# A change to a kernel

A Trainium2 kernel in raw Bass. Each change is traced through the code before it is run; then its result is given, and at the end why.

## The inputs

From the reference program:

~~~python
D_MODEL = 1024
BATCH = 1
SEQ = 128
DEPTH = 2
DEC_BATCH = 1
DEC_SEQ = 512
PAST_LEN = 128
GRID_W = 64
N_EVEN = (DEPTH + 1) // 2
N_ODD = DEPTH // 2
EPS = 1e-6
Q_BLOCK = 128
ROPE_BASE = 10000.0
B_HEADS = 8
B_KV_HEADS = 2
B_HEAD_DIM = 64
A_HEADS = 4
A_QK_DIM = 64
A_V_DIM = 128
A_CHUNK = 64
EVEN_IN = B_HEADS * B_HEAD_DIM + 2 * B_KV_HEADS * B_HEAD_DIM + A_HEADS * (2 * A_QK_DIM + 2 * A_V_DIM) + 4 * A_HEADS
EVEN_MIX = B_HEADS * B_HEAD_DIM + A_HEADS * A_V_DIM
C_HEADS = 8
C_Q_LORA = 384
C_KV_LORA = 256
C_NOPE = 64
C_ROPE = 32
C_V = 64
D_RNN = 512
RG_BLOCKS = 8
RG_BW = D_RNN // RG_BLOCKS
RG_C = 8.0
CONV_W = 4
CONV_LEFT = 2
ODD_IN = C_Q_LORA + C_KV_LORA + C_ROPE + 2 * D_RNN
ODD_MIX = C_HEADS * C_V + D_RNN
N_EXPERTS = 16
EXPERT_FF = 512
EC_CAPACITY = 2
kernel_name = 'hybrid_diffusion_prefix_step'
~~~

The reference program's inputs, by name, type and shape:

~~~text
x_prompt: float32 [1, 128, 1024]
x_sample: float32 [1, 512, 1024]
state_mlstm_C: float32 [1, 1, 2, 4, 64, 128]
state_mlstm_n: float32 [1, 1, 2, 4, 64]
state_mlstm_m: float32 [1, 1, 2, 4]
cache_gqa_k: float32 [1, 1, 128, 2, 64]
cache_gqa_v: float32 [1, 1, 128, 2, 64]
cache_mla_ckv: float32 [1, 1, 128, 256]
cache_mla_krope: float32 [1, 1, 128, 32]
state_rglru_h: float32 [1, 1, 2, 512]
c: float32 [1, 1024]
c_ctx: float32 [1024]
norm1_w: float32 [2, 1024]
norm2_w: float32 [2, 1024]
final_norm_w: float32 [1024]
ada_w: float32 [2, 1024, 6144]
ada_b: float32 [2, 6144]
ev_w_in: float32 [1, 1024, 2320]
ev_w_out: float32 [1, 1024, 1024]
gqa_q_norm: float32 [1, 64]
gqa_k_norm: float32 [1, 64]
mlstm_gate_b: float32 [1, 16]
mlstm_norm_w: float32 [1, 512]
od_w_in: float32 [1, 1024, 1696]
od_w_out: float32 [1, 1024, 1024]
mla_q_norm: float32 [1, 384]
mla_kv_norm: float32 [1, 256]
mla_w_uq: float32 [1, 384, 768]
mla_w_ukv: float32 [1, 256, 1024]
rg_conv_w: float32 [1, 4, 512]
rg_conv_b: float32 [1, 512]
rg_wa: float32 [1, 2, 8, 64, 64]
rg_ba: float32 [1, 2, 512]
rg_wx: float32 [1, 2, 8, 64, 64]
rg_bx: float32 [1, 2, 512]
rg_lambda: float32 [1, 2, 512]
router_w: float32 [2, 1024, 16]
exp_w_gate: float32 [2, 16, 1024, 512]
exp_w_up: float32 [2, 16, 1024, 512]
exp_w_down: float32 [2, 16, 512, 1024]
~~~

## The kernel

This version passes the check below. Parts that the changes do not touch are left out, as marked.

~~~python
import itertools
import math
from contextlib import ExitStack
import concourse.bass as bass
from concourse import mybir
F32 = mybir.dt.float32
F32R = mybir.dt.float32r
U32 = mybir.dt.uint32
I32 = mybir.dt.int32
BF16 = mybir.dt.bfloat16
ALU = mybir.AluOpType
ACT = mybir.ActivationFunctionType
AX = mybir.AxisListType
P = 128
D = 1024
KD = D // P
NS, NP = 512, 128
NT = NS + NP
TILES = NT // P
ST = NS // P
PT = ST
EPS = 1e-6
BH, BKV, BD = 8, 2, 64
AH, AQ, AV = 4, 64, 128
# ... lines 25 to 32 left out
CH, CQL, CKVL, CNOPE, CROPE, CV = 8, 384, 256, 64, 32, 64
CQK = CNOPE + CROPE
# ... lines 35 to 41 left out
class Steps:
    def __init__(self, eng, sem):
        self.eng, self.sem, self.n = eng, sem, 0
    def __call__(self, ins):
        self.n += 1
        ins.then_inc(self.sem, 1)
        return self.n
    def wait(self):
        self.eng.wait_ge(self.sem, self.n)
    def link(self, ins):
        self(ins)
        self.wait()
class Carve:
    def __init__(self, ap, at=0):
        self.ap, self.at = ap, at
    def __call__(self, *dims):
        n = 1
        for d in dims:
            n *= d
        assert self.at + n <= self.ap.shape[1], (self.at, n, self.ap.shape)
        a = self.ap[:, self.at:self.at + n]
        self.at += n
        if len(dims) == 1:
            return a
        names = "abcde"[:len(dims)]
        spec = "p (" + " ".join(names) + ") -> p " + " ".join(names)
        return a.rearrange(spec, **{k: v for k, v in zip(names[1:], dims[1:])})
def build(nc, A, O):
    ctx = ExitStack()
    with ctx:
# ... lines 72 to 86 left out
        def dram(name, shape):
            return nc.dram_tensor(name, shape, F32, kind="Internal").ap()
        x_rows = dram("x_rows", [NT, D])
        xm_rows = dram("xm_rows", [NT, D])
        mod_rows = dram("mod_rows", [2, 2, 6 * D])
        ring = sb("ring", [P, 6, 4096])
        xT = sb("xT", [P, KD, NT])
        xr = sb("xr", [P, TILES, D])
# ... lines 95 to 97 left out
        hold = sb("hold", [P, 2, D])
        psum = ctx.enter_context(nc.psum_tensor("psum", [P, 8, 512], F32))
# ... lines 100 to 102 left out
        ringf = ring[:, :, :].rearrange("p a b -> p (a b)")
        projf = proj[:, :, :].rearrange("p a b -> p (a b)")
        ring_r, xT_r, xr_r = rounded("ring", 6 * 4096), rounded("xT", KD * NT), rounded("xr", TILES * D)
# ... lines 106 to 124 left out
        def load_bias(sp, c, loaded):
            l, j = CHUNKS[c]
            for g in range(GRP):
                at = j * 2048 + g * 512
                sp.dma_start(modrow[32 * g:32 * g + 2, c % 2, :], A["ada_b"][l:l + 1, at:at + 512].to_broadcast([2, 512])).then_inc(loaded, 16)
        def chunk_rows(dve, own, c, banks):
            for g in range(GRP):
                q = slice(32 * g, 32 * g + 2)
                own(dve.tensor_tensor(modrow[q, c % 2, :], psum[q, banks[c % 2], :], modrow[q, c % 2, :], ALU.add))
            own.wait()
        def store_chunk(sp, c, stored):
            l, j = CHUNKS[c]
            for g in range(GRP):
                at = j * 2048 + g * 512
                sp.dma_start(mod_rows[l, :, at:at + 512], modrow[32 * g:32 * g + 2, c % 2, :]).then_inc(stored, 16)
# ... lines 140 to 142 left out
        xTl = xr_r.rearrange("p (t k c) -> p t k c", t=TILES, k=KD)
        GR = 52
        def cube(x, at, n):
            return x[:, at:at + KD * n].rearrange("p (k n) -> p k n", k=KD)
        def front_weight(i):
            c, n = FRONT_CUTS[i]
            raw_at = 2 * (i % 2) * 4096
            return cube(ringf, raw_at, n), cube(ring_r, raw_at + 4096, n), cube(ring_r, raw_at, n), A["ev_w_in"][0, :, c:c + n].rearrange("(k p) n -> p k n", p=P)
        R4 = Carve(ringf, 4 * 4096)
        gates = R4(8, P)
        g_f, g_i, g_b, g_a, g_m, g_w1, g_en, g_wk = (gates[:, i, :] for i in range(8))
        rhs = R4(2, 5)
        S8 = R4(5)
        mn8 = R4(1)
        mp52, nme, tmp5, tmp10, decw = R4(1), R4(1), R4(5), R4(10), R4(10)
        ZEROED = slice(4 * 4096, R4.at)
        nm_r = ring_r[:, R4.at:R4.at + P]
        R4(P)
# ... lines 161 to 166 stand in the diff
        XM = Carve(xm[:, :, :].rearrange("p a b -> p (a b)"))
        tabs, wqk, kc = XM(ST, 2, BD), XM(2, BD), XM(P)
        cols, dec = XM(4, GR), XM(2, 10)
        gtab = XM(8 + 5 + 10 + GR + GR)
        onehot_dh, onehot_step, onehot_dt, pick_raw, spread = (gtab[:, a:b] for a, b in ((0, 8), (8, 13), (13, 23), (23, 75), (75, 127)))
        selpair = XM(2, P)
# ... lines 173 to 179 stand in the diff
        carry = R2(2, 2, AV + 1)
        carryp = R2(2, 2, AV + 1)
        masks = R2(2, P)
        num_w = R2(512)
        identb = nc.alloc_sbuf_tensor_at("ml_ident", [P, P], BF16, offset=place["ring"] + 4 * R2.at)
        maskb = nc.alloc_sbuf_tensor_at("ml_masks", [P, 2, P], BF16, offset=place["ring"] + 4 * (R2.at + 64))
        assert R2.at + 64 + 128 <= 4 * 4096
        def col(kind, d, t, h=0, n=1):
            at = 32 * d + AH * t + h
            return cols[:, kind, at:at + n]
        def values_of(t, lo=0, n=AH):
            return proj[:, t, C_VA + 129 * lo:C_VA + 129 * (lo + n)].rearrange("p (h e) -> p h e", e=AV + 1)
        def front():
            s = {n: sem("f0_" + n) for n in ("consts", "cin", "silu", "fixed", "ada", "row_act", "row_dve", "modT", "modcol", "recip", "diag", "tmp", "tmpa", "xhigh",
                                             "gb", "ssq", "root", "own", "mown", "turned", "mm", "act", "dve",
                                             "used", "rows", "stored0", "stored1", "bias0", "bias1", "xlow", "whigh", "wlow", "zero", "m0", "tabs", "late", "ones",
                                             "gT", "gL", "gB", "rhs", "e8", "S", "mp", "gM", "gE", "decw", "cT", "cols", "pick", "bits",
                                             "sq", "hsum", "hroot", "normed", "kcache", "rot", "roped", "group", "g_act", "g_dve", "half", "out", "aown", "down")}
# ... lines 198 to 203 left out
            junk = turned_q.rearrange("p a b -> p (a b)")[:, 0:D]
            diag = roped.rearrange("p a b -> p (a b)")[:, 0:2 * P].rearrange("p (a c) -> p a c", a=2)
# ... lines 206 to 251 left out
            def heads(x):
                return x.rearrange("p (h d) -> p h d", d=BD)
            with nc.Block("front") as block:
                @block.sync
                def _(sp):
# ... lines 257 to 275 left out
                    sp.dma_start(c_rows[0:KD, :], A["c"].rearrange("a (k p) -> (a k) p", p=P)).then_inc(s["consts"], 16)
                    sp.dma_start(c_rows[KD:2 * KD, :], A["c_ctx"].rearrange("(k p) -> k p", p=P)).then_inc(s["consts"], 16)
                    sp.dma_start(c_rows[2 * KD:3 * KD, :], A["norm1_w"][0].rearrange("(k p) -> k p", p=P)).then_inc(s["consts"], 16)
                    sp.dma_start(c_rows[3 * KD:5 * KD, :], A["ada_b"][0, 0:2 * D].rearrange("(k p) -> k p", p=P)).then_inc(s["consts"], 16)
                    sp.dma_start(ident[:, :], A["ident"]).then_inc(s["consts"], 16)
                    for k in range(KD):
                        sp.dma_start(first_buf[k], piece_source(0, k)).then_inc(s_ada[k], 16)
                    for t in range(TILES):
                        sp.dma_start(xr[:, t, :], A["x_sample"][0, t * P:(t + 1) * P, :] if t < ST else A["x_prompt"][0]).then_inc(x_in[t], 16)
                        if t in (0, 4):
                            sp.dma_start(weights[t // 4][0], weights[t // 4][3]).then_inc(w_in[t // 4], 16)
                    sp.dma_start(gate_b, A["mlstm_gate_b"].to_broadcast([P, 16])).then_inc(s["gb"], 16)
                    sp.wait_ge(s["zero"], 1)
                    with nc.allow_non_contiguous_dma(reason="8 words"):
                        sp.dma_start(S8[0:8, 0:1], A["state_mlstm_m"][0, 0].rearrange("d (h e) -> (d h) e", e=1)).then_inc(s["m0"], 16)
# ... lines 291 to 323 left out
                def _(pe):
# ... lines 325 to 342 left out
                    def turn(n):
                        pe.wait_ge(s["diag"], n + 1)
                        if n >= 2:
                            pe.wait_ge(s["tmp"], n - 1)
# ... lines 347 to 351 left out
                        mm.then_inc(s["turned"], 1)
# ... lines 353 to 360 left out
                    def piece(n):
                        c, k = pieces[n]
                        pe.wait_ge(s_p[n % NMOD], 16 * (n // NMOD + 1))
                        if n == 0:
                            pe.wait_ge(s["tmp"], ST)
# ... lines 366 to 436 left out
                def _(act):
# ... lines 438 to 490 left out
                    for what, n in plan:
# ... lines 492 to 498 left out
                        elif what == "apply":
# ... lines 500 to 504 left out
                            for k in range(4, KD):
                                ins = act.activation(xm[:, n % 2, k * P:(k + 1) * P], bank(5 + 2 * (n % 2))[:, (k - 4) * P:(k - 3) * P], ACT.Identity,
                                                     scale=modcol[:, 1, k, c:c + 1], bias=modcol[:, 0, k, c:c + 1])
                            ins.then_inc(s["tmpa"], 1)
                            act.wait_ge(s["tmp"], n + 1)
# ... lines 510 to 517 left out
                        elif what == "norm_a":
                            act.wait_ge(s["act"], act_done(2 * TILES + n))
                            act.wait_ge(s["dve"], dve_done(2 * TILES + n))
                            if n >= 2:
                                act.wait_ge(s["roped"], n - 1)
                            act.activation(roped[:, n % 2, :], proj[:, n, 0:640], ACT.Square).then_inc(s["sq"], 1)
                            act.wait_ge(s["hsum"], n + 1)
                            act.activation(hroot[:, 10 * n:10 * n + 10], hsum[:, 10 * n:10 * n + 10], ACT.Sqrt, scale=1.0 / BD, bias=EPS).then_inc(s["hroot"], 1)
# ... lines 526 to 528 left out
                def _(dve):
                    own = Steps(dve, s["own"])
                    mown = Steps(dve, s["mown"])
                    def apply(t):
                        dve.wait_ge(s["turned"], t + 1)
# ... lines 534 to 538 left out
                        ins.then_inc(s["tmp"], 1)
                        dve.wait_ge(s["xhigh"], t + 1)
                        dve.tensor_tensor(xTl[:, t], xm[:, t % 2, :].rearrange("p (k c) -> p k c", k=KD), xTh[:, :, t * P:(t + 1) * P], ALU.subtract).then_inc(s["xlow"], 1)
# ... lines 542 to 552 left out
                    def weights_low(i):
                        raw, high, low = weights[i][0:3]
                        for k in range(0, KD, 2):
                            dve.wait_ge(s["whigh"], 4 * i + k // 2 + 1)
                            dve.tensor_tensor(low[:, k:k + 2, :], raw[:, k:k + 2, :], high[:, k:k + 2, :], ALU.subtract).then_inc(s["wlow"], 1)
# ... lines 558 to 574 left out
                    def gate(step):
                        both = ((slice(0, 20), P - 1), (slice(32, GR), 0))
                        if step == 1:
                            dve.wait_ge(s["zero"], 1)
# ... lines 579 to 608 left out
                        elif step == 3:
# ... lines 610 to 618 left out
                            dve.wait_ge(s["zero"], 2)
# ... lines 620 to 646 left out
                    def norm_c(t):
# ... lines 648 to 653 left out
                        dve.sem_inc(s["roped"], 1)
                    def group(g):
                        what, t = groups[g]
                        b = 4 + g % 2
                        if what == "kc":
                            dve.wait_ge(s["group"], g + 1)
                            own(dve.tensor_copy(kT[0][0:64, 0:P], psum[0:64, b, 0:P]))
                            dve.tensor_copy(kT[1][64:P, 0:P], psum[64:P, b, 0:P]).then_inc(s["g_dve"], 1)
                        elif what == "kmq":
                            dve.wait_ge(s["group"], g + 1)
                            own(dve.tensor_copy(kT[0][0:64, (t + 1) * P:(t + 2) * P], psum[0:64, b, 0:P]))
                            dve.tensor_copy(kT[1][64:P, (t + 1) * P:(t + 2) * P], psum[64:P, b, 0:P]).then_inc(s["g_dve"], 1)
# ... lines 666 to 668 left out
                    for what, n in plan:
# ... lines 670 to 674 left out
                        elif what == "xs":
                            dve.wait_ge(s["root"], n + 1)
                            dve.reciprocal(rstd[:, n:n + 1], rstd[:, n:n + 1]).then_inc(s["recip"], 1)
                            if n >= 2:
                                dve.wait_ge(s["turned"], n - 1)
# ... lines 680 to 691 left out
                        elif what == "norm_a":
                            dve.wait_ge(s["sq"], n + 1)
                            dve.tensor_reduce(hsum[:, 10 * n:10 * n + 10], heads(roped[:, n % 2, :]), AX.X, ALU.add).then_inc(s["hsum"], 1)
# ... lines 695 to 707 left out
                def _(pool):
                    pool.memset(ringf[:, ZEROED], 0.0).then_inc(s["zero"], 1)
                    pool.memset(nm_r.bitcast(F32), 0.0).then_inc(s["zero"], 1)
# ... lines 711 to 715 left out
                    for t in range(ST):
                        pool.wait_ge(s["normed"], t + 1)
                        if t >= 2:
                            pool.wait_ge(s["roped"], t - 1)
                        x = proj[:, t, 0:640].rearrange("p (h a u i) -> p h a u i", a=2, u=2, i=16)
                        o = turned_q[:, t % 2, :].rearrange("p (h a u i) -> p h a u i", a=2, u=2, i=16)
                        sn = tabs[:, t, 1, :].rearrange("p (a u i) -> p a u i", a=2, u=2)
# ... lines 723 to 740 stand in the diff
            KW = s2(4, AH, AQ)
            QW = s2(2, AH * AQ)
            mq1 = s2(2, 2, NS)
            sq = s2(512)
# ... lines 745 to 759 left out
            with nc.Block("mlstm") as block:
                @block.gpsimd
                def _(pool):
                    for n, (d, i) in enumerate(steps):
                        t = turn_of(d, i)
                        if n >= 2:
                            pool.wait_ge(s["qt"], n - 1)
                        pool.tensor_tensor(QW[:, n % 2, :].rearrange("p (h d) -> p h d", d=AQ), proj[:, t, C_QA:C_QA + AH * AQ].rearrange("p (h d) -> p h d", d=AQ),
# ... lines 768 to 773 stand in the diff
                        d, i = sums[u]
                        t = tile_of(d, i)
                        pe.wait_ge(s["kw"], u + 1)
                        if u >= 4:
# ... lines 778 to 790 left out
                    def bounds(i, d):
# ... lines 792 to 794 left out
                        pe.matmul(bank(2 + d).rearrange("p (i n) -> p i n", i=4), identb[:, :], maskb[:, d, :].unsqueeze(1).to_broadcast([P, 4, P]),
                                  start=True, stop=False, skip_group_check=True)
                        for n in range(4):
                            r, j = n // 2, n % 2
                            mm = pe.matmul(psum[:, 2 + d, n * P:(n + 1) * P], pick[0:64 + GR, 32 * d + AH * t + 2 * j + r:32 * d + AH * t + 2 * j + r + 1].to_broadcast([64 + GR, P]), nm_r[0:64 + GR, :],
# ... lines 800 to 824 left out
                    def turn(n):
                        t = order[n]
                        pe.wait_ge(s["ready"], n + 1)
                        if n >= 4:
                            pe.wait_ge(s["copied"], n - 3)
                        for k in range(4):
                            mm = pe.transpose(bank(n % 4)[:, k * P:(k + 1) * P], HA[:, t, k * P:(k + 1) * P], ident[:, :])
                        mm.then_inc(s["turned"], 1)
# ... lines 833 to 839 left out
                    for i, t in enumerate(order):
# ... lines 841 to 851 left out
                        if i:
                            pe.wait_ge(s["both"], i)
# ... lines 854 to 858 left out
                def _(act):
# ... lines 860 to 875 left out
                    def squares(i):
                        act.wait_ge(s["both"], i + 1)
# ... lines 878 to 889 left out
                    for i in range(TILES):
                        if i + 1 < TILES:
                            exponent(i + 1, 0)
                        if i == TILES - 1:
                            act.wait_ge(s["sq"], i)
                            act.activation(rs[:, 0:4 * i], ssq[:, 0:4 * i], ACT.Sqrt, scale=1.0 / AV, bias=EPS).then_inc(s["root"], 1)
# ... lines 896 to 900 left out
                    act.activation(rs[:, 4 * TILES - 4:4 * TILES], ssq[:, 4 * TILES - 4:4 * TILES], ACT.Sqrt, scale=1.0 / AV, bias=EPS).then_inc(s["last_root"], 1)
                    for n, t in enumerate(order):
                        act.wait_ge(s["turned"], n + 1)
                        act.activation(xT[:, 4:8, t * P:(t + 1) * P], bank(n % 4).rearrange("p (k c) -> p k c", k=4), ACT.Copy).then_inc(s["copied"], 1)
                @block.vector
                def _(dve):
                    own = Steps(dve, s["own"])
                    def weigh_keys(u):
# ... lines 909 to 912 left out
                        dve.tensor_tensor(KW[:, u % 4], proj[:, t, C_KA:C_KA + AH * AQ].rearrange("p (h d) -> p h d", d=AQ),
                                          col(3, d, t, 0, AH).unsqueeze(2).to_broadcast([P, AH, AQ]), ALU.mult).then_inc(s["kw"], 1)
# ... lines 915 to 945 left out
                    def backward(i):
# ... lines 947 to 955 left out
                        ins.then_inc(s["both"], 1)
# ... lines 957 to 962 left out
                    def gated(n):
# ... lines 964 to 968 left out
                        ins.then_inc(s["ready"], 1)
# ... lines 970 to 987 left out
                    dve.wait_ge(s["last_root"], 1)
# ... lines 989 to 991 left out
                def _(sp):
                    sp.wait_ge(s["carry"], len(sums))
                    for d in range(2):
                        for r in range(2):
                            sp.dma_start(O[2][0, 0, d, r::2].rearrange("j d e -> d j e"), carryp[r * 64:r * 64 + 64, d, :, 0:AV]).then_inc(s["h"], 16)
                            with nc.allow_non_contiguous_dma(reason="words"):
                                sp.dma_start(O[3][0, 0, d, r::2].rearrange("j (d e) -> d j e", e=1), carryp[r * 64:r * 64 + 64, d, :, AV:AV + 1]).then_inc(s["h"], 16)
# ... lines 999 to 1005 stand in the diff
            Pb = tmp(NB, NT)
            mx, nb, rsum, rr = (small[:, 300 + 8 * i:300 + 8 * i + NB] for i in range(4))
            units = [(h, t) for h in range(heads) for t in range(TILES)]
            wide = [t < ST for _, t in units]
            N = len(units)
            NSL = len(slots)
            HALF = NT // 2
# ... lines 1013 to 1019 stand in the diff
                return u % TILES == 3
            def wait_rows(eng, u):
                before = (u + TILES - 4) // TILES
                if by_act(u):
                    eng.wait_ge(s["na"], before + 1)
                else:
                    eng.wait_ge(s["n"], u - before + 1)
            with nc.Block(name) as block:
# ... lines 1028 to 1034 stand in the diff
                        h, t = units[u]
                        wait_rows(pe, u)
                        if u >= 1:
                            pe.wait_ge(s["c0"], u)
                        for j in range(TILES if wide[u] else 1):
                            mm = pe.transpose(psum[:, 4 + j // 4, (j % 4) * P:(j % 4 + 1) * P], Pb[:, u % NB, j * P:(j + 1) * P], ident[:, :])
                        mm.then_inc(s["t"], 1)
                    def values(pair):
# ... lines 1043 to 1046 left out
                        for j in range(TILES):
                            for r in range(2):
                                h = 2 * pair + r
                                pe.matmul(psum[64 * r:64 * r + 64, 6, :], v_of(h, 0, j), slots[h % NSL][:, j, :], start=(j == 0), stop=(j == TILES - 1))
                        for r in range(2):
                            h = 2 * pair + r
                            mm = pe.matmul(psum[64 * r:64 * r + 64, 7, 0:P], v_of(h, PT, 0), ctxT[:, h % 4, :], start=True, stop=True)
                        mm.then_inc(s["o"], 1)
                    for i in range(N + NB - 1):
                        if i < N:
                            h, t = units[i]
# ... lines 1058 to 1069 stand in the diff
                            turn(u)
                            if u % (2 * TILES) == 1 and u > 1:
                                values(u // (2 * TILES) - 1)
                    values(heads // 2 - 1)
                @block.vector
                def _(dve):
                    if "vector" in extra:
                        extra["vector"](dve)
                    own = Steps(dve, s["own"])
                    def take(pair):
                        dve.wait_ge(s["o"], pair + 1)
                        dve.tensor_copy(xT[:, pair, 0:NS], psum[:, 6, :]).then_inc(s["out"], 1)
                        dve.tensor_copy(xT[:, pair, NS:NT], psum[:, 7, 0:P]).then_inc(s["out"], 1)
                    for i in range(N + NB - 1):
                        if i < N:
                            dve.wait_ge(s["s"], i + 1)
                            own.link(dve.tensor_reduce(mx[:, i % NB:i % NB + 1], scores(i), AX.XY if wide[i] else AX.X, ALU.max))
                            if i >= NB:
                                dve.wait_ge(s["p"], i - NB + 1)
                            dve.tensor_scalar(nb[:, i % NB:i % NB + 1], mx[:, i % NB:i % NB + 1], -scale, None, ALU.mult).then_inc(s["max"], 1)
# ... lines 1090 to 1095 left out
                        if i >= NB - 1:
# ... lines 1097 to 1101 left out
                            if wide[u]:
                                dve.tensor_copy(slots[h % NSL][:, :, t * P:(t + 1) * P], psum[:, 4:6, :].rearrange("p a (b c) -> p (a b) c", c=P)[:, 0:TILES, :]).then_inc(s["c0"], 1)
# ... lines 1104 to 1111 left out
                def _(act):
                    if "scalar" in extra:
                        extra["scalar"](act)
                    for i in range(N + NB - 1):
                        if i < N:
# ... lines 1117 to 1119 left out
                            act.activation(rows(i), scores(i), ACT.Exp, bias=nb[:, i % NB:i % NB + 1], scale=scale,
                                           accum_out=rsum[:, i % NB:i % NB + 1]).then_inc(s["p"], 1)
                        if 1 <= i <= N and by_act(i - 1):
                            u = i - 1
                            act.wait_ge(s["sum"], u + 1)
                            act.activation(Pb[:, u % NB, :], Pb[:, u % NB, :], ACT.Copy, scale=rr[:, u % NB:u % NB + 1]).then_inc(s["na"], 1)
                @block.gpsimd
                def _(pool):
                    if "gpsimd" in extra:
                        extra["gpsimd"](pool)
                    for u in range(N):
# ... lines 1131 to 1133 left out
                        w = NT if wide[u] else P
                        pool.tensor_scalar(Pb[:, u % NB, 0:w], Pb[:, u % NB, 0:w], rr[:, u % NB:u % NB + 1], None, ALU.mult).then_inc(s["n"], 1)
        idx = sb("idx", [CAP, NE], I32)
        gate = sb("gate", [CAP, NE])
        wv = ringf[:, 0:2 * 4096].rearrange("p (k n) -> p k n", k=KD)
# ... lines 1139 to 1154 stand in the diff
        for e in range(1, NE):
            EXPERT_ORDER += [(0, e), (1, e), (2, e - 1)]
        EXPERT_ORDER.append((2, NE - 1))
        PLACE_OF = {w: m for m, w in enumerate(EXPERT_ORDER)}
        NSLOT, NHIGH, HW = 8, 6, 2048
        SLOT_AT = (4, 5, 2, 3, 0, 1, 6, 7)
        span_of = {n: place[n] for n in ("ring", "xT", "xr")}
        assert span_of["xT"] == span_of["ring"] + 4 * 6 * 4096 and span_of["xr"] == span_of["xT"] + 4 * KD * NT
        wraw = [nc.alloc_sbuf_tensor_at(f"wraw{i}", [P, 4096], F32, offset=place["ring"] + 4 * 4096 * SLOT_AT[i]) for i in range(NSLOT)]
        wlow = [nc.alloc_sbuf_tensor_at(f"wlow{i}", [P, 4096], F32R, offset=place["ring"] + 4 * 4096 * SLOT_AT[i]) for i in range(NSLOT)]
        def load_weights(sp, l, m, ready):
            n, e = EXPERT_ORDER[m]
            src = A[EXPERT_W[n]][l, e].rearrange("(p k) n -> p (k n)", p=P)
            sp.dma_start(wraw[m % NSLOT][:, :], src).then_inc(ready[m % NSLOT], 16)
        def expert_semaphores(l):
            return [sem(f"x{l}_w{i}") for i in range(NSLOT)]
        def out_and_route(l, early, ready):
            s = {n: sem(f"o{l}_{n}") for n in ("mods", "mm", "gx", "x", "sq", "root", "own", "xm", "turned", "copied",
                                              "lg", "mx", "ex", "pt", "pown", "recip", "aff", "affT", "top", "it", "st", "row0", "row1",
                                              "whigh", "wlow", "xhigh", "xlow")}
            cs = Carve(projf)
            mods, nw = cs(2, 2, D), cs(D)
            junk = cs(D)
# ... lines 1178 to 1180 left out
            affT = cs(NT)
# ... lines 1182 to 1189 left out
            with nc.Block(f"out_{l}") as block:
                @block.sync
                def _(sp):
                    for cond in range(2):
                        for j in range(2):
                            sp.dma_start(mods[:, cond, j, :], mod_rows[l, cond:cond + 1, (3 + j) * D:(4 + j) * D].to_broadcast([P, D])).then_inc(s["mods"], 16)
                    sp.dma_start(nw, A["norm2_w"][l:l + 1, :].to_broadcast([P, D])).then_inc(s["mods"], 16)
                    with nc.allow_non_contiguous_dma(reason="64-byte rows"):
                        sp.dma_start(rw, A["router_w"][l].rearrange("(k p) e -> p k e", p=P)).then_inc(s["mods"], 16)
                    for m in range(2):
                        load_weights(sp, l, m, ready)
                    for t in range(TILES):
                        sp.wait_ge(s["x"], 2 * (t + 1))
                        sp.dma_start(x_rows[t * P:(t + 1) * P, :], xr[:, t, :]).then_inc(s["st"], 16)
# ... lines 1204 to 1213 left out
                def _(pe):
# ... lines 1215 to 1229 left out
                    def turn(t):
                        pe.wait_ge(s["xm"], t + 1)
                        for h in range(2):
                            if t >= 1:
                                pe.wait_ge(s["copied"], 2 * (t - 1) + h + 1)
                            for k in range(4):
                                mm = pe.transpose(bank(4 + h)[:, k * P:(k + 1) * P], xm[:, t % 2, (4 * h + k) * P:(4 * h + k + 1) * P], ident[:, :])
                            mm.then_inc(s["turned"], 1)
                    def logits(t):
                        pe.wait_ge(s["copied"], 2 * t + 2)
# ... lines 1240 to 1269 left out
                def _(dve):
                    own = Steps(dve, s["own"])
                    def residual(t, h):
                        u = 2 * t + h
                        dve.wait_ge(s["mm"], u + 1)
                        dve.tensor_tensor(g, bank(u % 4), hold[:, t // ST, h * 512:(h + 1) * 512], ALU.mult).then_inc(s["gx"], 1)
                        dve.wait_ge(s["gx"], u + 1)
                        dve.tensor_tensor(xr[:, t, h * 512:(h + 1) * 512], xr[:, t, h * 512:(h + 1) * 512], g, ALU.add).then_inc(s["x"], 1)
                        dve.wait_ge(s["x"], u + 1)
                    def norm(t):
                        dve.wait_ge(s["root"], t + 1)
                        own.link(dve.reciprocal(rstd[:, t:t + 1], rstd[:, t:t + 1]))
                        if t >= 2:
                            dve.wait_ge(s["turned"], 2 * (t - 1))
# ... lines 1284 to 1288 left out
                    def softmax_start(c):
# ... lines 1290 to 1292 left out
                        dve.tensor_tensor(soft[:, q], v, mxs[:, q].unsqueeze(2).to_broadcast([P, q.stop - q.start, NE]), ALU.subtract).then_inc(s["mx"], 1)
                    def softmax_end(c):
# ... lines 1295 to 1298 left out
                        dve.tensor_tensor(soft[:, q], soft[:, q], sums[:, q].unsqueeze(2).to_broadcast([P, q.stop - q.start, NE]), ALU.mult).then_inc(s["aff"], 1)
                    LO, AT, ROUNDS = (0, NS), (0, CAPS), (CAPS // 8, CAPP // 8)
# ... lines 1301 to 1303 left out
                    def choose(c, lo, hi):
                        a = affT[0:NE, LO[c]:(LO + (NT,))[c + 1]]
                        for r in range(lo, hi):
                            at = AT[c] + 8 * r
# ... lines 1308 to 1312 left out
                    def rows_low(t):
                        dve.wait_ge(s["xhigh"], t + 1)
                        dve.tensor_tensor(xT_r.rearrange("p (k n) -> p k n", k=KD)[:, :, t * P:(t + 1) * P], xT[:, :, t * P:(t + 1) * P], xh[:, t % 2],
                                          ALU.subtract).then_inc(s["xlow"], 1)
                    rows_low(0)
                    for q in range(4):
                        dve.wait_ge(s["whigh"], q + 1)
                        dve.tensor_tensor(wv_low[:, 2 * q:2 * q + 2, :], wv[:, 2 * q:2 * q + 2, :], wv_high[:, 2 * q:2 * q + 2, :], ALU.subtract).then_inc(s["wlow"], 1)
                    rows_low(1)
                    dve.wait_ge(early["gm"], 32)
                    dve.wait_ge(early["x"], 16 * TILES)
# ... lines 1324 to 1339 left out
                    dve.wait_ge(s["turned"], 2 * (PT - 1))
# ... lines 1341 to 1355 left out
                def _(pool):
                    own = Steps(pool, s["pown"])
                    pool.wait_ge(early["gm"], 32)
                    pool.wait_ge(early["x"], 16 * TILES)
                    pool.wait_ge(s["mods"], 16 * 6)
                    for h in range(2):
# ... lines 1362 to 1364 left out
                        pool.tensor_tensor(xr[:, PT, half], xr[:, PT, half], g2[:, h, :], ALU.add).then_inc(s["x"], 1)
# ... lines 1366 to 1669 left out
        kT2 = Carve(ringf, 10752)(CH, NT + P)
# ... lines 1671 to 1688 left out
        def odd_ahead():
# ... lines 1690 to 1712 left out
            def vector_before(dve):
                own = Steps(dve, s["own"])
# ... lines 1715 to 1717 left out
                for c in range(2):
                    scale = par[:, 2 * KD * c + KD:2 * KD * (c + 1)]
# ... lines 1720 to 1726 left out
        def odd_front(x_in):
# ... lines 1728 to 1774 left out
            with nc.Block("odd_front") as block:
# ... lines 1776 to 1931 left out
                def _(act):
# ... lines 1933 to 1993 left out
                    for what, n in plan:
# ... lines 1995 to 2001 left out
                        elif what == "apply":
# ... lines 2003 to 2006 left out
                            for k in range(4, KD):
                                ins = act.activation(xm[:, n % 2, k * P:(k + 1) * P], bank(5 + 2 * (n % 2))[:, (k - 4) * P:(k - 3) * P], ACT.Identity,
                                                     scale=par[:, c + KD + k:c + KD + k + 1], bias=par[:, c + k:c + k + 1])
# ... lines 2010 to 2026 left out
                        elif what == "sq":
                            act.wait_ge(s["dve"], dve_done(N - 1))
                            act.wait_ge(s["act"], act_done(PO1_END - 1))
                            for t in range(TILES):
# ... lines 2031 to 2035 left out
                                act.activation(bank(6, CKVL), po[:, t, CQL:KR0], ACT.Square, scale=CKVL ** -0.5, accum_out=ssq2[:, 2 * t + 1:2 * t + 2]).then_inc(s["sq"], 1)
# ... lines 2037 to 2039 left out
                        elif what == "scan":
                            act.wait_ge(s["b"], n + 1)
                            act.activation(th[n], th[n], ACT.Sqrt, scale=-1.0).then_inc(s["sqrt"], 1)
# ... lines 2043 to 2062 left out
                def _(dve):
                    own = Steps(dve, s["own"])
                    def apply(t):
                        dve.wait_ge(s["turned"], t + 1)
# ... lines 2067 to 2072 left out
                        ins.then_inc(s["tmp"], 1)
                        dve.wait_ge(s["xhigh"], t + 1)
                        dve.tensor_tensor(xTl[:, t], xm[:, t % 2, :].rearrange("p (k c) -> p k c", k=KD), xTh[:, :, t * P:(t + 1) * P], ALU.subtract).then_inc(s["xlow"], 1)
                    def weights_low(i):
                        raw, high, low = odd_w[i][0:3]
                        for k in range(0, KD, 2):
                            if i >= 2:
                                dve.wait_ge(s["whigh"], 4 * (i - 2) + k // 2 + 1)
                            dve.tensor_tensor(low[:, k:k + 2, :], raw[:, k:k + 2, :], high[:, k:k + 2, :], ALU.subtract).then_inc(s["wlow"], 1)
# ... lines 2082 to 2141 left out
                    for what, n in plan:
# ... lines 2143 to 2146 left out
                        elif what == "add":
                            dve.wait_ge(x_in[n], 16)
                            dve.wait_ge(s["sel"], n + 1)
                            dve.tensor_tensor(xr[:, n, :], xr[:, n, :], psum[:, SEL_BANK[n]:SEL_BANK[n] + 2, :].rearrange("p a n -> p (a n)"), ALU.add).then_inc(s["add"], 1)
                        elif what == "xs":
                            dve.wait_ge(s["root"], n + 1)
                            dve.reciprocal(rstd[:, n:n + 1], rstd[:, n:n + 1]).then_inc(s["recip"], 1)
                            if n >= 2:
                                dve.wait_ge(s["turned"], n - 1)
# ... lines 2156 to 2177 left out
                def _(pool):
                    pool.memset(rgbd, 0.0).then_inc(s["zero"], 1)
                    for lo, hi in ((0, XS), (XS + NS, XPR), (XPR + NP, XL)):
                        pool.memset(xp[:, :, lo:hi], 0.0).then_inc(s["zero"], 1)
# ... lines 2182 to 2184 left out
                    for n in range(8):
                        pool.wait_ge(s["sg"], 2 * n + 2)
                        for (lo, w), at in zip(SPANS, (0, CP)):
                            pool.tensor_tensor(It[n][:, lo:lo + w], It[n][:, lo:lo + w], xc[n // 2][:, at:at + w], ALU.mult).then_inc(s["y"], 1)
                    for f in range(4):
                        pool.wait_ge(s["h"], 4 * f + 4)
                        pool.tensor_copy(cend[:, f:f + 1], th[2 * f][:, NT - 1:NT]).then_inc(s["cend"], 1)
# ... lines 2192 to 2196 left out
                    for h in range(1, CH):
                        pool.tensor_copy(kT2[64:96, h, :], kT2[64:96, 0, :]).then_inc(s["krd"], 1)
# ... lines 2199 to 2202 left out
        def final_norm(x_in):
# ... lines 2204 to 2208 left out
            with nc.Block("final_norm") as block:
                @block.sync
                def _(sp):
                    sp.dma_start(nw, A["final_norm_w"].rearrange("(a n) -> a n", a=1).to_broadcast([P, D])).then_inc(s["w"], 16)
                    for t in range(TILES):
                        sp.wait_ge(s["y"], t + 1)
                        dst = O[1][0, t * P:(t + 1) * P, :] if t < ST else O[0][0]
                        sp.dma_start(dst, xr[:, t, :]).then_inc(s["out"], 16)
# ... lines 2217 to 2224 left out
                def _(act):
                    for t in range(TILES):
                        act.wait_ge(s["add"], t + 1)
                        act.activation(junk, xr[:, t, :], ACT.Square, accum_out=ssq[:, t:t + 1]).then_inc(s["sq"], 1)
                        act.wait_ge(s["sq"], t + 1)
                        act.activation(rstd[:, t:t + 1], ssq[:, t:t + 1], ACT.Sqrt, scale=1.0 / D, bias=EPS).then_inc(s["root"], 1)
                @block.vector
                def _(dve):
                    def add(t):
                        dve.wait_ge(x_in[t], 16)
                        dve.wait_ge(s["sel"], t + 1)
                        dve.tensor_tensor(xr[:, t, :], xr[:, t, :], psum[:, SEL_BANK[t]:SEL_BANK[t] + 2, :].rearrange("p a n -> p (a n)"), ALU.add).then_inc(s["add"], 1)
                    add(0)
                    add(1)
                    for t in range(TILES):
# ... lines 2240 to 2244 left out
                        dve.scalar_tensor_tensor(out=xr[:, t, :], in0=xr[:, t, :], scalar=rstd[:, t:t + 1], in1=nw, op0=ALU.mult, op1=ALU.mult).then_inc(s["y"], 1)
                        if t + 2 < TILES:
                            add(t + 2)
        front()
# ... lines 2249 to 2256 stand in the diff
                return vctx[:, g * 64:g * 64 + 64]
            return proj[:, (j - 1) if t < ST else PT, C_VB + g * 64:C_VB + g * 64 + 64]
# ... lines 2259 to 2266 stand in the diff
        experts(0, ready, odd_ahead(), x_in)
        odd_front(x_in)
        clear_semaphores()
        early = {n: sem("e1_" + n) for n in ("w", "gm", "x")}
# ... lines 2271 to 2277 stand in the diff
        x_in = [sem(f"x2_in{t}") for t in range(TILES)]
        experts(1, ready, None, x_in)
        final_norm(x_in)
# ... lines 2281 to 2311 left out
def kernel(**inputs):
# ... lines 2313 to 2316 left out
    arrays, A = {}, {}
    for name, a in [*inputs.items(), *tables().items()]:
        a = np.ascontiguousarray(a)
        arrays[f"in_{name}_dram"] = a
        A[name] = nc.dram_tensor(f"in_{name}_dram", a.shape, mybir.dt.from_np(a.dtype), kind="ExternalInput").ap()
# ... lines 2322 to 2325 left out
~~~

## The check

Each version is built for the chip and then run in the instruction-level simulator with its race detector on. The run must end, and the outputs must be finite and agree with the reference within bounds. A version can fail by a data race, a semaphore race, a deadlock, NaN or inf, wrong values, a read of memory that it has not written, or a refusal by the build. The simulator fills memory that was never written with NaN and refuses most reads of bytes that still belong to an earlier tile. The race detector takes semaphore waits and drains, with what follows from them, as order. Queue order serves between TensorE's matmuls and transposes, except in the row-tile case below; on another engine it does not order a compute instruction's write after an earlier compute instruction's read, whatever the distance. It also counts as data races, when nothing orders them, two engines on one PSUM bank and 32-partition quadrant, reads included; two matmuls from different row tiles of one tiling mode into one bank and quadrant; and two Pool instructions in which different Q7 cores both read or both write the same 16 partitions, the cores being counted from each operand's start partition. A wait on an engine's compute instruction covers its earlier compute instructions. Most reads of SBUF or PSUM bytes last written under another tensor's name are refused, padding included.

## Change 1, to the kernel above

~~~diff
--- before.py
+++ after.py
@@ -161,6 +161,7 @@
         one = R4(1)
         pick = ring_r[:, R4.at:R4.at + GR]
         R4(GR)
+        ROPED_AT = R4.at
         roped = R4(2, 640)
         turned_q = R4(2, 640)
         graw = R4(4, TILES, AH)
@@ -173,7 +174,14 @@
         gate_b = small[:, 192:208]
         R2 = Carve(ringf, 2 * 4096)
         qT = R2(4, NT)
+        K_AT = (R2.at, ROPED_AT)
         kT = [R2(NT + P), roped.rearrange("p a b -> p (a b)")[:, 0:NT + P]]
+        k_high = [ring_r[:, at:at + NT + P] for at in K_AT]
+        k_low = [ring_r[:, at:at + NT + P] for at in (5 * 4096 + 4 * NT, 5 * 4096 + 5 * NT + P)]
+        k_low_words = [ringf[:, at:at + NT + P] for at in (5 * 4096 + 4 * NT, 5 * 4096 + 5 * NT + P)]
+        k_high_words = [ringf[:, at:at + NT + P] for at in K_AT]
+        q_pair = xr_r.rearrange("p (h n) -> p h n", h=BH)
+        q_pair_words = xr[:, :, :].rearrange("p a b -> p (a b)").rearrange("p (h n) -> p h n", h=BH)
         vctx = R2(BKV * BD)
         ML_AT = R2.at
         mqT, mkT = R2(2, NT), R2(2, NT)
@@ -723,18 +731,13 @@
                         for u in range(2):
                             for a in range(2):
                                 pool.tensor_tensor(o[:, :, a, u, :], x[:, :, a, 1 - u, :], sn[:, a, u, :].unsqueeze(1).to_broadcast([P, 10, 16]), ALU.mult).then_inc(s["rot"], 1)
-                    pool.wait_ge(s["roped"], TILES)
-                    pool.memset(kT[1][0:64, :], 0.0).then_inc(s["zero"], 1)
-                    pool.wait_ge(s["mm"], 4 * TILES)
-                    pool.memset(kT[0][64:P, :], 0.0).then_inc(s["zero"], 1)
                     pool.wait_ge(s["late"], 16 * 11)
-                    pool.wait_ge(s["zero"], 4)
                     pool.tensor_copy(identb[:, :], ident[:, :]).then_inc(s["bits"], 1)
                     pool.tensor_copy(maskb[:, :, :], masks).then_inc(s["bits"], 1)
         def mlstm():
             s = {n: sem("ml_" + n) for n in ("kw", "upd", "carry", "qw", "qt", "qc", "ow",
                                              "mask", "E", "st", "W", "inter", "out", "own", "dn", "fwd", "both", "sq", "root",
-                                             "last_root", "ready", "turned", "copied", "h")}
+                                             "last_root", "halves", "ready", "turned", "copied", "h")}
             s2 = Carve(ringf)
             E = s2(2, 2, 4, P)
             CS = s2(2, ST - 1, 2, AV + 1)
@@ -768,6 +771,23 @@
                                            col(1, d, t, 0, AH).unsqueeze(2).to_broadcast([P, AH, AQ]), ALU.mult).then_inc(s["qw"], 1)
                     for t in range(TILES):
                         pool.tensor_tensor(OA[:, t], OA[:, t], w, ALU.mult).then_inc(s["ow"], 1)
+                    halves = Steps(pool, s["halves"])
+                    both = (slice(0, 64), slice(64, P))
+                    def key_halves(g):
+                        own, other = both[g], both[1 - g]
+                        halves.link(pool.tensor_copy(k_low[g][own], kT[g][own]))
+                        halves(pool.tensor_copy(k_high[g][other], k_low_words[g][own]))
+                        halves.link(pool.tensor_tensor(k_low[g][own], kT[g][own], k_low_words[g][own], ALU.subtract))
+                        halves(pool.tensor_copy(k_high[g][own], kT[g][own]))
+                        halves.link(pool.tensor_copy(k_low[g][other], k_low_words[g][own]))
+                    def query_halves(g):
+                        own, other = both[g], both[1 - g]
+                        four = slice(4 * g, 4 * g + 4)
+                        halves.link(pool.tensor_copy(q_pair[own, four], qT[own]))
+                        halves.link(pool.tensor_tensor(q_pair[other, four], qT[own], q_pair_words[own, four], ALU.subtract))
+                    for g in range(2):
+                        key_halves(g)
+                        query_halves(g)
                 @block.tensor
                 def _(pe):
                     def add_sum(u):
@@ -999,7 +1019,7 @@
                     with nc.allow_non_contiguous_dma(reason="words"):
                         sp.dma_start(O[4][0, 0].rearrange("d (h e) -> (d h) e", e=1), mn8[0:8]).then_inc(s["h"], 16)
                     sp.wait_ge(s["h"], 16 * 9)
-        def attention(name, heads, scale, q_of, k_of, v_of, slots, tmp, extra=None):
+        def attention(name, heads, scale, q_of, k_of, v_of, slots, tmp, extra=None, short=0):
             s = {n: sem(f"{name}_{n}") for n in ("s", "max", "p", "sum", "n", "na", "t", "c0", "o", "out", "own")}
             extra = extra or {}
             NB = 4
@@ -1013,7 +1033,7 @@
             ctxT = xm[:, 0, 0:4 * P].rearrange("p (h n) -> p h n", h=4)
             def scores(u):
                 b = 2 * (u % 2)
-                return psum[:, b:b + 2, 0:HALF] if wide[u] else psum[:, b, 0:P]
+                return psum[:, b:b + 2, 0:HALF] if wide[u] else psum[:, b, short:short + P]
             def rows(u):
                 return Pb[:, u % NB, :].rearrange("p (a n) -> p a n", a=2) if wide[u] else Pb[:, u % NB, 0:P]
             def by_act(u):
@@ -1028,7 +1048,7 @@
                 @block.sync
                 def _(sp):
                     if "sync" in extra:
-                        extra["sync"](sp)
+                        extra["sync"](sp, s["p"])
                 @block.tensor
                 def _(pe):
                     def turn(u):
@@ -1058,12 +1078,11 @@
                             b = 2 * (i % 2)
                             if i >= 2:
                                 pe.wait_ge(s["p"], i - 1)
-                            k = k_of(h, t)
-                            if wide[i]:
-                                for a in range(2):
-                                    mm = pe.matmul(psum[:, b + a, 0:HALF], q_of(h, t), k[:, a * HALF:(a + 1) * HALF], start=True, stop=True)
-                            else:
-                                mm = pe.matmul(psum[:, b, 0:P], q_of(h, t), k, start=True, stop=True)
+                            parts = k_of(h, t)
+                            for a in range(2 if wide[i] else 1):
+                                w = slice(a * HALF, (a + 1) * HALF) if wide[i] else slice(0, short + P)
+                                for n, k in enumerate(parts):
+                                    mm = pe.matmul(psum[:, b + a, 0:w.stop - w.start], q_of(h, t), k[:, w], start=(n == 0), stop=(n == len(parts) - 1))
                             mm.then_inc(s["s"], 1)
                         if i >= NB - 1:
                             u = i - NB + 1
@@ -1139,16 +1158,22 @@
         wv_low = ring_r[:, 0:2 * 4096].rearrange("p (k n) -> p k n", k=KD)
         wv_high = ring_r[:, 2 * 4096:4 * 4096].rearrange("p (k n) -> p k n", k=KD)
         def out_loads(l, w_out, s):
-            def issue(sp):
+            def issue(sp, scored):
                 sp.dma_start(wv, w_out.rearrange("(k p) n -> p k n", p=P)).then_inc(s["w"], 16)
+                if l == 0:
+                    for cond in range(2):
+                        sp.dma_start(hold[:, cond, :], mod_rows[l, cond:cond + 1, 2 * D:3 * D].to_broadcast([P, D])).then_inc(s["gm"], 16)
                 for t in range(TILES):
+                    if l == 0:
+                        sp.wait_ge(scored, TILES * (((t + 1) * D - 1) // NT + 1))
                     if l:
                         src = x_rows[t * P:(t + 1) * P, :]
                     else:
                         src = A["x_sample"][0, t * P:(t + 1) * P, :] if t < ST else A["x_prompt"][0]
                     sp.dma_start(xr[:, t, :], src).then_inc(s["x"], 16)
-                for cond in range(2):
-                    sp.dma_start(hold[:, cond, :], mod_rows[l, cond:cond + 1, 2 * D:3 * D].to_broadcast([P, D])).then_inc(s["gm"], 16)
+                if l:
+                    for cond in range(2):
+                        sp.dma_start(hold[:, cond, :], mod_rows[l, cond:cond + 1, 2 * D:3 * D].to_broadcast([P, D])).then_inc(s["gm"], 16)
             return issue
         EXPERT_W = ("exp_w_gate", "exp_w_up", "exp_w_down")
         EXPERT_ORDER = [(0, 0), (1, 0)]
@@ -2249,8 +2274,8 @@
         mlstm()
         clear_semaphores()
         def even_keys(h, t):
-            k = kT[h // 4]
-            return k[:, 0:NT] if t < ST else k[:, NT:NT + P]
+            keys = slice(0, NT) if t < ST else slice(NT - P, NT + P)
+            return [k[h // 4][:, keys] for k in (k_high, k_low)]
         def even_values(h, t, j):
             g = h // 4
             if t < ST and j == 0:
@@ -2259,8 +2284,8 @@
         early = {n: sem("e0_" + n) for n in ("w", "gm", "x")}
         tmp = Carve(ringf, ML_AT)
         slots = [proj[:, :, 0:512], proj[:, :, C_QA:C_QA + 512], tmp(TILES, NS), tmp(TILES, NS)]
-        attention("gqa", BH, BD ** -0.5, lambda h, t: qT[:, h % 4, t * P:(t + 1) * P],
-                  even_keys, even_values, slots, Carve(ringf, 5 * 4096), extra={"sync": out_loads(0, A["ev_w_out"][0], early)})
+        attention("gqa", BH, BD ** -0.5, lambda h, t: q_pair[:, h, t * P:(t + 1) * P],
+                  even_keys, even_values, slots, Carve(ringf, 5 * 4096), extra={"sync": out_loads(0, A["ev_w_out"][0], early)}, short=P)
         ready = expert_semaphores(0)
         out_and_route(0, early, ready)
         x_in = [sem(f"x1_in{t}") for t in range(TILES)]
@@ -2271,7 +2296,7 @@
         tmp = Carve(ringf, MLA_TOP)
         slots = SLOT_C + [tmp(TILES, NS), tmp(TILES, NS)]
         attention("mla", CH, CQK ** -0.5, lambda h, t: qT2[0:CQK, h, t * P:(t + 1) * P],
-                  lambda h, t: kT2[0:CQK, h, 0:NT] if t < ST else kT2[0:CQK, h, NT:NT + P],
+                  lambda h, t: [kT2[0:CQK, h, 0:NT] if t < ST else kT2[0:CQK, h, NT:NT + P]],
                   lambda h, t, j: v2[j if t < ST else TILES][:, h * CV:(h + 1) * CV], slots, tmp, extra={"sync": out_loads(1, A["od_w_out"][0], early)})
         ready = expert_semaphores(1)
         out_and_route(1, early, ready)
~~~

### Trace

1. Hunks in order.
 - R4 gains `ROPED_AT`, a number and not a slot.
 - R2 gains `K_AT`, `k_high`, `k_low`, their `_words` forms over `ringf`, and `q_pair` with `q_pair_words` over `xr`.
 - The front Pool stream loses two memsets of kT's unused halves and three waits.
 - mlstm gains semaphore `halves` and 14 Pool instructions.
 - `attention` gains `short`; short scores move to columns `short:short + P`; the sync extra receives `s["p"]`; the score matmul loops over `parts`.
 - `out_loads` gates xr loads on `scored` for l == 0 and moves the `hold` loads ahead.
 - gqa passes q_pair, two key parts and `short=P`; mla passes a one-element list.

2. Addresses, in words. R4 starts at 16384. gates take 1024, rhs 10, S8 5, mn8 1, then 1+1+5+10+10, giving 17451. nm_r brings it to 17579, `one` to 17580, pick to 17632 = ROPED_AT. kT[1] is roped's first 768 words, 17632 to 18400, so `k_high[1]` covers the same bytes. qT is 8192 to 10752, so `K_AT[0]` = 10752, and kT[0] ends at 11520. k_low is 20480+2560 = 23040 to 23808, and 20480+3200+128 = 23808 to 24576, exactly the ring's end. All are in bounds.

3. Does the attention overwrite the key parts? Pb = tmp(4, 640) runs 20480 to 23040 and stops where k_low[0] begins. The two tmp slots run from ML_AT = 11648 to 11648+5120 = 16768, between k_high[0] and k_high[1]. No overlap. In mlstm, the printed s2 carves E 2048, CS 1548, KW 1024, QW 512, mq1 2048 and sq 512 reach 7692. Lines 745 to 759 are left out; no printed carve reaches slot 5.

4. Removed waits and memsets. Before, matmuls read 128 rows of kT with the foreign half zeroed. Now k_high[g] and k_low[g] are written on both halves over all 768 columns, so the zeros are not needed. The `zero` wait of 4 loses both its increments and its waiter together. The other printed waits on `zero` ask for 1 and 2, and the two remaining memsets supply these. identb and maskb still wait for `late`. Closed.

5. Arithmetic for g = 0, own = 0:64, other = 64:128. `k_low[own]` first holds kh, `k_high[other]` = kh, `k_low[own]` becomes k - kh, `k_high[own]` = kh in place of kT, `k_low[other]` = kl. q_pair[own] = qh and q_pair[other] = q - qh. The 128-row products sum to qh·kh + ql·kh + qh·kl + ql·kl. For g = 1 the halves swap and heads 4 to 7 use kT[1] on 64:128. If every instruction completes in turn, the values are right.

6. Ordering inside `key_halves`. `Steps.link` increments and waits; plain `halves(...)` only increments.
 - I1: `halves.link(pool.tensor_copy(k_low[g][own], kT[g][own]))`; count 1, waited.
 - I2: `halves(pool.tensor_copy(k_high[g][other], k_low_words[g][own]))`; count 2, not waited. Reads words 23040 to 23808 on partitions 0 to 63.
 - I3: `halves.link(pool.tensor_tensor(k_low[g][own], kT[g][own], k_low_words[g][own], ALU.subtract))`; count 3. Writes those same words and partitions; its wait comes after it is issued.
 Does anything order I3's write after I2's read? The last wait before I3 is for 1, which covers I1 only. No other engine's increment lies between them, and Pool is not exempt from the check's rule that queue order does not order a write after an earlier read. The Trainium skill's GPSIMD page says consecutive Pool instructions are no barrier between the Q7 cores and completion gates only what waits on the semaphore. I2 additionally moves data from partitions 0 to 63 to 64 to 127, so a same-partition argument does not cover it. The pair is unordered: likely a write-after-read race. If I3 overtook, k_high[other] would receive kl. With g = 1 the same happens at words 23808 to 24576, partitions 64 to 127.

7. The remaining pairs of this helper. I4 `halves(pool.tensor_copy(k_high[g][own], kT[g][own]))` writes kT's bytes in place after I3's link to 3, which covers I1 and I3 as readers. I5 `halves.link(pool.tensor_copy(k_low[g][other], k_low_words[g][own]))` reads what I3 wrote after that wait, and its output half was untouched. I4 and I5 touch different words. Query halves: both are links, so the subtract reads a completed q_pair[own]. Only I2 to I3 stays open.

8. Names. k_low is written through `ring_r` and read back through `ringf`; q_pair is likewise written through `xr_r` and read through `xr`. Is `rounded("ring", ...)` a second tensor with its own name? If so, I2's read would be refused. The helper's body is in left-out lines 72 to 86, so this stays a possible alternative and not a finding. `pool.memset(nm_r.bitcast(F32), 0.0)` writes through the rounded view, which hints at separate ownership but does not settle it.

9. The xr reload. xr tile t covers q_pair words up to 1024(t+1) - 1. t = 0: 1023 // 640 + 1 = 2 heads, wait 10; t = 2: 3071 // 640 + 1 = 5, wait 25; t = 4: 5119 // 640 + 1 = 8, wait 40 = N. ACT's exp of unit u follows `s`, which that unit's last score matmul increments, so p at those counts means the q reads are over. Producing p needs no xr load, so there is no cycle. The hold total stays 32, the x total 80.

10. Scores. Wide units: two 384-column groups in banks b and b+1, each with start on the first part and stop on the second. mla: short = 0, w = 0:128, one part, as before. The PSUM reuse wait `p >= i - 1` is unchanged.

11. Weighing. Space, bounds, values, reload order and deadlock close. The xr reuse in mlstm depends partly on unseen HA and OA placement. The likely fault in printed lines is I2's unwaited read of k_low[g][own] against I3's write, present on every run of `key_halves`. The cross-name read is the rival and would come one instruction earlier, but rests on an unseen helper. The forecast is a data race on Pool in mlstm.

Verdict before the run: it fails with a data race (chance of passing: 6 in 100).

### Result

The version read memory that it had not written, or went out of bounds.

~~~text
RuntimeError: Attempt to read data for sbuf tensor ring (id: 6) accessed memory that's potentially conflicting with
  - ring_rounded_49 (line 78, 
~~~

## Trying a fix

Step 8's rival is confirmed: the message, cut after "(line 78,", refuses reading `ring` (id: 6) against `ring_rounded_49`, whose line 78 is left out. I2 likely comes first; `q_pair_words` repeats the slip. Views need the rounded name; step 6's I2 also gets its wait.

~~~diff
--- before.py
+++ after.py
@@ -179,8 +179,8 @@
         k_high = [ring_r[:, at:at + NT + P] for at in K_AT]
         k_low = [ring_r[:, at:at + NT + P] for at in (5 * 4096 + 4 * NT, 5 * 4096 + 5 * NT + P)]
-        k_low_words = [ringf[:, at:at + NT + P] for at in (5 * 4096 + 4 * NT, 5 * 4096 + 5 * NT + P)]
-        k_high_words = [ringf[:, at:at + NT + P] for at in K_AT]
+        k_low_words = [k.bitcast(F32) for k in k_low]
+        k_high_words = [k.bitcast(F32) for k in k_high]
         q_pair = xr_r.rearrange("p (h n) -> p h n", h=BH)
-        q_pair_words = xr[:, :, :].rearrange("p a b -> p (a b)").rearrange("p (h n) -> p h n", h=BH)
+        q_pair_words = xr_r[:, 0:BH * NT].bitcast(F32).rearrange("p (h n) -> p h n", h=BH)
         vctx = R2(BKV * BD)
         ML_AT = R2.at
@@ -777,5 +777,5 @@
                         own, other = both[g], both[1 - g]
                         halves.link(pool.tensor_copy(k_low[g][own], kT[g][own]))
-                        halves(pool.tensor_copy(k_high[g][other], k_low_words[g][own]))
+                        halves.link(pool.tensor_copy(k_high[g][other], k_low_words[g][own]))
                         halves.link(pool.tensor_tensor(k_low[g][own], kT[g][own], k_low_words[g][own], ALU.subtract))
                         halves(pool.tensor_copy(k_high[g][own], kT[g][own]))
~~~

Every read of a rounded half now goes through the name that wrote it, by the same bitcast that the `nm_r` memset uses, and `kT` is read only on partitions still last written through `ringf`. The added wait puts I3's write after I2's read; each count remains self-supplied by Pool. Space is unchanged. What remains is whether name tracking separates partitions in `kT`, and unseen users of `xr` or slot 5 in mlstm. Chance of passing: 77 in 100.

The patched version passed the check.

The run confirms that the patch satisfies the name rule; it was not run on a chip. For the reads it only quiets the check, since bytes and values stay the same. By the check's rule Pool's queue order does not order a write after an earlier read, which was the ground for giving I2 its wait. The Q7 cores do not need that wait, as I2's source and I3's output both start at `own`. The cut message names no instruction, but in Pool's printed order I2 is the first such read.

## Why change 1 failed

The deciding rule comes from the check: most reads of SBUF or PSUM bytes last written under another tensor's name are refused. Before the change the score matmuls read `kT`, and the copies and memsets that filled it wrote through the same `ringf` views; no printed line wrote those keys through `ring_r`. By the code only the checker objects to the two names: the first read follows a completed write, because `link` waits. A chip was not run.

The trace in hindsight. Step 8 found the place but left it as "a possible alternative". The printed call `rounded("ring", 6 * 4096)` takes a name and a size, not an access pattern, while `wraw` and `wlow` are separately named tensors at one offset. With the check's name rule, that pointed to refusal. Step 11 even noted that this read comes one instruction earlier, yet ranked it second.

Step 6 forecast a race between the unwaited copy and the subtract that overwrites its source. The patched version adds the wait, so its pass does not show whether the check would have objected. The step's remark that "a same-partition argument does not cover it" is false: cores count from each operand's start partition, and the source read and the later write both start at `own`, so one core serves each 16 partitions in both, and it finishes its share of the copy before it starts the subtract.

Step 10's "two 384-column groups" is false too: `HALF = NT // 2` is 320. The verdict of failure held, but not its reason.

To carry over. When a change writes bytes under one tensor's name and reads them under another's, in either direction, check the name of the last writer as well as the order. A helper that takes a tensor's name and size is a sign of a second tensor.
